# A change to a kernel

A Trainium2 kernel in raw Bass for eight cores. Each change is traced through the code before it is run; then its result is given, and at the end why.

## The inputs

From the reference program:

~~~python
D_MODEL = 2048
BATCH = 2
SEQ = 4096
DEPTH = 1
HEAD_DIM = 128
HEADS_PER_GROUP = 8
DILATED_GROUPS = ((128, 1), (512, 4), (2048, 16))
N_ATTN_GROUPS = len(DILATED_GROUPS)
ATTN_QKV = N_ATTN_GROUPS * HEADS_PER_GROUP * HEAD_DIM
ATTN_OUT = HEADS_PER_GROUP * HEAD_DIM
BLK = 128
ROPE_THETA = 500000.0
ROT_DIM = HEAD_DIM // 4
POOL_SIZES = (2, 4, 8, 16)
POOL_WIDTH = D_MODEL // 2
POOL_GROUP = POOL_WIDTH // len(POOL_SIZES)
IN_COLS = 3 * ATTN_QKV + ATTN_OUT + 2 * POOL_WIDTH + 2 * D_MODEL
NORM_EPS = 1e-6
kernel_name = "hybrid_dilated_attn_pool_gated_merge"
def setup_inputs(seed: int = 0) -> dict:
    key = jax.random.key(seed)
    ks = jax.random.split(key, 12)
    f = jnp.float32
    x = jax.random.normal(ks[0], (BATCH, SEQ, D_MODEL), f)
    norm_gain = 1.0 + 0.02 * jax.random.normal(ks[1], (D_MODEL,), f)
    w_in = jax.random.normal(ks[2], (D_MODEL, IN_COLS), f) * D_MODEL ** -0.5
    b_gates = 0.02 * jax.random.normal(ks[3], (2 * D_MODEL,), f)
    q_norm_gain = 1.0 + 0.02 * jax.random.normal(ks[4], (HEAD_DIM,), f)
    k_norm_gain = 1.0 + 0.02 * jax.random.normal(ks[5], (HEAD_DIM,), f)
    pool_maps = jax.random.normal(ks[6], (len(POOL_SIZES), POOL_GROUP, POOL_GROUP), f) * POOL_GROUP ** -0.5
    pool_scale = 1.0 + 0.1 * jax.random.normal(ks[7], (POOL_WIDTH,), f)
    w_branch_attn = jax.random.normal(ks[8], (ATTN_OUT, D_MODEL), f) * ATTN_OUT ** -0.5
    w_branch_pool = jax.random.normal(ks[9], (POOL_WIDTH, D_MODEL), f) * POOL_WIDTH ** -0.5
    w_out = jax.random.normal(ks[10], (D_MODEL, D_MODEL), f) * D_MODEL ** -0.5
    return {"x": x, "norm_gain": norm_gain, "w_in": w_in, "b_gates": b_gates,
            "q_norm_gain": q_norm_gain, "k_norm_gain": k_norm_gain,
            "pool_maps": pool_maps, "pool_scale": pool_scale,
            "w_branch_attn": w_branch_attn, "w_branch_pool": w_branch_pool, "w_out": w_out}
~~~

## The kernel

This version passes the check below. Parts that the changes do not touch are left out, as marked.

~~~python
import numpy as np
import concourse.bass as bass
import concourse.mybir as mybir
from concourse.bass_utils import run_bass_kernel_spmd
F32 = mybir.dt.float32
BF16 = mybir.dt.bfloat16
AF = mybir.ActivationFunctionType
ALU = mybir.AluOpType
D = 2048
KC = 16
TOWN = 1024
THALO = 2048
NTOK = TOWN + THALO
SEQ = 4096
EPS = 1e-6
NHEAD = 8
SQ128 = float(np.sqrt(128.0))
PRE = 16
CQ, CK, CV, CZA, CU, CZP, CG = 0, 3072, 6144, 9216, 10240, 11264, 12288
C_QG, C_KG, C_PS, C_BG, C_IC = 0, 1, 2, 10, 42
NCST = 42 + 64
M_A, M_B, M_C = 0, 512, 1024
NMSK = 1536
T_G = (0, 1152, 2688)
NTAB = 1152 + 1536 + 3072
class Buf:
    __slots__ = ("name", "w", "r")
    def __init__(self, name):
        self.name = name
        self.w = None
        self.r = {}
class Op:
    __slots__ = ("eng", "fn", "deps", "signal", "semval", "key", "seq", "isdma", "end")
class Sched:
    ENGS = ("pe", "act", "dve", "pool", "sp")
    def __init__(self, nc, sems):
        self.nc = nc
        self.sems = sems
        self.streams = {e: [] for e in self.ENGS}
        self.seqctr = {k: 0 for k in sems}
        self.semcnt = {k: 0 for k in sems}
        self.waited = {e: {k: 0 for k in sems} for e in self.ENGS}
        self.T = {e: 0.0 for e in self.ENGS}
        self.chan = {e: 0.0 for e in self.ENGS}
    def op(self, eng, fn, reads=(), writes=(), dsem=None, cost=0.2, kb=0, behind=()):
        o = Op()
        o.eng = eng
        o.fn = fn
        o.signal = False
        o.semval = None
        o.isdma = dsem is not None
        o.key = dsem if dsem is not None else eng
        o.seq = self.seqctr[o.key]
        self.seqctr[o.key] += 1
        deps = {}
        def add(d):
            if d is None or d is o:
                return
            cur = deps.get(d.key)
            if cur is None or cur.seq < d.seq:
                deps[d.key] = d
        for b in behind:
            add(b.w)
        for b in reads:
            add(b.w)
        for b in writes:
            add(b.w)
            for d in b.r.values():
                add(d)
        for b in reads:
            b.r[o.key] = o
        for b in writes:
            b.w = o
            b.r = {}
        o.deps = deps
        at = self.T[eng]
        for d in deps.values():
            if not (d.eng == "pe" and eng == "pe"):
                at = max(at, d.end + 0.1)
        if o.isdma:
            self.T[eng] = at + 0.1
            self.chan[eng] = max(self.chan[eng], at + 1.5) + kb / (270.0 if kb >= 1024 else 540.0)
            o.end = self.chan[eng] + 0.7
        else:
            self.T[eng] = at + cost
            o.end = at + cost + (0.25 if eng == "pe" else 0.05)
        self.streams[eng].append(o)
        return o
    def ready_at(self, reads, writes):
        at = 0.0
        for b in reads:
            if b.w is not None and b.w.key != "pe":
                at = max(at, b.w.end)
        for b in writes:
            if b.w is not None and b.w.key != "pe":
                at = max(at, b.w.end)
            for d in b.r.values():
                if d.key != "pe":
                    at = max(at, d.end)
        return at
    def emit(self):
# ... lines 102 to 104 left out
        for e in self.ENGS:
            for o in streams[e]:
# ... lines 107 to 111 left out
                for d in o.deps.values():
                    if d.eng == "pe" and o.eng == "pe" and not d.isdma:
                        continue
                    d.signal = True
# ... lines 116 to 125 left out
        def run(ename, eng):
            w = waited[ename]
            for o in streams[ename]:
                for k, d in o.deps.items():
                    if d.eng == "pe" and ename == "pe" and not d.isdma:
                        continue
                    if w[k] < d.semval:
# ... lines 133 to 141 left out
        with nc.Block() as block:
            @block.tensor
            def _(t):
                run("pe", t)
            @block.scalar
            def _(a):
                run("act", a)
            @block.vector
            def _(v):
                run("dve", v)
            @block.gpsimd
            def _(g):
                run("pool", g)
            @block.sync
            def _(s):
                run("sp", s)
class Ring:
    def __init__(self, tiles, name):
        self.t = tiles
        self.n = len(tiles)
        self.B = [Buf(f"{name}{i}") for i in range(self.n)]
        self.ctr = 0
        self.owner = [None] * self.n
    def next_free(self):
        return self.owner[self.ctr % self.n] is None
    def next_owner(self):
        return self.owner[self.ctr % self.n]
    def take(self, owner):
        i = self.ctr % self.n
        self.ctr += 1
        self.owner[i] = owner
        return i
    def free(self, i):
        self.owner[i] = None
class Cond:
    __slots__ = ("reads", "writes", "rings", "after", "heavy")
    def __init__(self, reads=(), writes=(), rings=(), after=(), heavy=0.0):
        self.heavy = heavy
        self.reads = reads
        self.writes = writes
        self.rings = rings
        self.after = after
class Task:
    def __init__(self, gen_fn):
        self.done = False
        self.cond = None
        self.gen = gen_fn(self)
class Tasks:
    MARGIN = 0.6
    def __init__(self, S):
        self.S = S
        self.live = []
    def spawn(self, gen_fn):
        t = Task(gen_fn)
        self.live.append(t)
        self.step(t)
        return t
    def step(self, t):
        try:
            t.cond = next(t.gen)
        except StopIteration:
            t.done = True
            self.live.remove(t)
    def when(self, t):
        c = t.cond
        at = self.S.ready_at(c.reads, c.writes) + self.MARGIN
        for r in c.rings:
            i = r.ctr % r.n
            at = max(at, self.S.ready_at((), (r.B[i],)) + self.MARGIN)
        return at
    def can(self, t):
        c = t.cond
        return all(a.done for a in c.after) and all(r.next_free() for r in c.rings)
    def ready(self, t):
        return self.can(t) and self.when(t) <= self.S.T["pe"]
    def force(self, t):
        c = t.cond
        for a in c.after:
            self.finish(a)
        for r in c.rings:
            while not r.next_free():
                self.force(r.next_owner())
        self.step(t)
    def finish(self, t):
        while not t.done:
            self.force(t)
    def acquire(self, ring):
        while not ring.next_free():
            self.force(ring.next_owner())
    def pump(self, n=2):
        T = self.S.T
        for _ in range(n):
            for t in self.live:
                if not t.cond.heavy and self.ready(t):
                    self.step(t)
                    break
            else:
                late = max(T["dve"], T["act"]) - T["pe"]
                for t in self.live:
                    if t.cond.heavy and late <= t.cond.heavy and self.ready(t):
                        self.step(t)
                        break
                else:
                    return
    def drain(self, which=None):
        def left():
            return [t for t in self.live if which is None or t in which]
        while left():
            ls = [t for t in left() if self.can(t)]
            if ls:
                t = min(ls, key=lambda x: self.when(x))
                self.step(t)
            else:
                self.force(left()[0])
def build_program(debug=False):
    nc = bass.Bass("TRN2", target_bir_lowering=False)
    xh = nc.dram_tensor("xh", [NTOK, D], F32, kind="ExternalInput").ap()
    w_in = nc.dram_tensor("w_in", [128 * 128, KC * 128], F32, kind="ExternalInput").ap()
    w_y = nc.dram_tensor("w_y", [16 * 128, 16 * 128], F32, kind="ExternalInput").ap()
    w_out = nc.dram_tensor("w_out", [4 * 128, KC * 512], F32, kind="ExternalInput").ap()
    pmaps = nc.dram_tensor("pmaps", [128, 8 * 256], F32, kind="ExternalInput").ap()
    gain = nc.dram_tensor("gain", [128, D], F32, kind="ExternalInput").ap()
    cst_d = nc.dram_tensor("cst", [128, NCST], F32, kind="ExternalInput").ap()
    idn_d = nc.dram_tensor("idn", [128, 128], F32, kind="ExternalInput").ap()
    msk_d = nc.dram_tensor("msk", [128, NMSK], F32, kind="ExternalInput").ap()
    tab_d = nc.dram_tensor("tab", [64, NTAB], F32, kind="ExternalInput").ap()
    out_d = nc.dram_tensor("out", [TOWN, D], F32, kind="ExternalOutput").ap()
    pt_d = nc.dram_tensor("pt_spill", [128, 8 * TOWN], BF16, kind="Internal").ap()
    from contextlib import ExitStack
    es = ExitStack()
    with es:
        base = ((int(nc.sbuf_base) + 63) // 64) * 64
        limit = int(nc.sbuf_top)
        pos = [base]
        def place(name, shape, dt, at=None):
            n = 1
            for s in shape[1:]:
                n *= s
            nbytes = n * (4 if dt == F32 else 2)
            if at is None:
                at = pos[0]
                pos[0] += ((nbytes + 31) // 32) * 32
                assert pos[0] <= limit, (name, pos[0], limit)
            assert at + nbytes <= limit, (name, at, nbytes, limit)
            return nc.alloc_sbuf_tensor_at("s_" + name, shape, dt, offset=at)
        class Zone:
            def __init__(self, at, size):
                self.at, self.end = at, at + size
            def put(self, name, shape, dt):
                n = 1
                for s in shape[1:]:
                    n *= s
                nbytes = n * (4 if dt == F32 else 2)
                t = place(name, shape, dt, at=self.at)
                self.at += ((nbytes + 31) // 32) * 32
                assert self.at <= self.end, (name, self.at, self.end)
                return t
        hTo = place("hTo", [128, KC, PRE + TOWN], BF16)
        hTo_at = pos[0] - KC * (PRE + TOWN) * 2
        hTh_at = pos[0]
        hTh = place("hTh", [128, KC, THALO], BF16)
        aT_at = pos[0]
        aT = place("aT", [128, NHEAD, TOWN], BF16)
        zs_t = [place(f"zs{i}", [128, TOWN], F32, at=aT_at + 4 * TOWN * 2 + i * TOWN * 4) for i in range(2)]
        NW = 4
        wr = place("wr", [128, NW, KC, 128], BF16)
        mskb = place("mskb", [128, NMSK], BF16)
        ident = place("ident", [128, 128], BF16)
        tab_at = pos[0]
        tab = place("tab", [64, NTAB], BF16)
        cst = place("cst", [128, NCST], F32)
        ones = place("ones", [128, 128], BF16)
        halfb = place("halfb", [128, 32], F32)
        stat = place("stat", [128, 3 * 24], F32)
        dfix = place("dfix", [128, 16], F32)
        sq_t = [place(f"sq{i}", [128, 512], BF16) for i in range(2)]
        rr_t = [place(f"rr{i}", [128, 512], F32) for i in range(2)]
        R_at = pos[0]
        R_size = limit - R_at
        zA = Zone(R_at, R_size)
        xt_t = [zA.put(f"xt{i}", [128, D], F32) for i in range(3)]
        xn_t = [zA.put(f"xn{i}", [128, D], BF16) for i in range(2)]
        gb = zA.put("gb", [128, D], F32)
        UW = PRE + TOWN
        uext0 = [zA.put(f"ua{i}", [128, UW], F32) for i in range(2)]
        zM = Zone(tab_at, NTAB * 2)
        pm = zM.put("pm", [128, 8, 256], BF16)
        uext1 = [zA.put("ub0", [128, UW], F32), zM.put("ub1", [128, UW], F32)]
        ptr_t = [zA.put(f"pt{i}", [128, TOWN], BF16) for i in range(2)]
        zB = Zone(R_at, R_size)
        vS2 = zB.put("vSc", [128, 24, 256], BF16)
        vS1 = zB.put("vSb", [128, 12, 256], BF16)
        kS = [None, None]
        qS = [None, None]
        rot_t = [None, None]
        kS[1] = zB.put("kS1", [128, 3072], BF16)
        qS[1] = zB.put("qS1", [128, 1024], BF16)
        rot_t[1] = zB.put("rot1", [64, 1024], BF16)
        E_t = [zB.put(f"E{i}", [128, 512], BF16) for i in range(3)]
        kS[0] = zB.put("kS0", [128, 3072], BF16)
        qS[0] = zB.put("qS0", [128, 1024], BF16)
        ND_t = [zB.put(f"ND{i}", [128, 2, TOWN], F32) for i in range(2)]
        rot_t[0] = zB.put("rot0", [64, 1024], BF16)
        vS_t = [vS1, vS2]
        zC = Zone(R_at, R_size)
        mT = zC.put("mT", [128, KC, TOWN], BF16)
        wo = [None] * 4
        wo[0] = zC.put("wo0", [128, KC, 512], BF16)
        zH = Zone(hTh_at, KC * THALO * 2)
        pT = zH.put("pT", [128, 8, TOWN], BF16)
        tg_at = zH.at
        tga_t = [zH.put(f"tga{i}", [128, TOWN], F32) for i in range(3)]
        tgp_t = [zH.put(f"tgp{i}", [128, TOWN], F32) for i in range(3)]
        wo[1] = zH.put("wo1", [128, KC, 512], BF16)
        zT = Zone(tg_at, 6 * TOWN * 4)
        xr_t = [zT.put(f"xr{i}", [128, 512], F32) for i in range(4)]
        ob_t = [zT.put(f"ob{i}", [128, 512], F32) for i in range(4)]
        wo[2] = place("wo2", [128, KC, 512], BF16, at=hTh_at)
        wo[3] = place("wo3", [128, KC, 512], BF16, at=hTo_at)
        def psb(name):
            return es.enter_context(nc.psum_tensor("p_" + name, [128, 512], F32))
        pp_t = [psb(f"pp{i}") for i in range(3)]
        pS = psb("pS")
        psc_t = [psb(f"psc{i}") for i in range(2)]
        pnd_t = [psb(f"pnd{i}") for i in range(2)]
        semnames = (["pe", "act", "dve", "pool", "sp"] + [f"dw{i}" for i in range(NW)]
                    + [f"dx{i}" for i in range(4)] + [f"dc{i}" for i in range(8)] + [f"dp{i}" for i in range(3)]
                    + [f"drot{i}" for i in range(4)] + [f"dwo{i}" for i in range(4)]
                    + [f"dr{i}" for i in range(4)] + [f"do{i}" for i in range(4)])
        sems = {k: es.enter_context(nc.semaphore("s_" + k)) for k in semnames}
        S = Sched(nc, sems)
        TK = Tasks(S)
        B_hO = [Buf(f"hO{i}") for i in range(9)]
        B_hH = [Buf(f"hH{i}") for i in range(16)]
        B_aT = [Buf(f"aT{h}") for h in range(NHEAD)]
        B_wr = [Buf(f"wr{i}") for i in range(NW)]
        B_msk, B_id, B_tab, B_cst, B_ones, B_halfb = (Buf("msk"), Buf("id"), Buf("tab"), Buf("cst"), Buf("ones"),
                                                      Buf("halfb"))
        pp = Ring(pp_t, "pp")
        psc = Ring(psc_t, "psc")
        pnd = Ring(pnd_t, "pnd")
        B_pS = Buf("pS")
        sq = Ring(sq_t, "sq")
        rr = Ring(rr_t, "rr")
        def inherit(new, olds):
            for o in olds:
                for d in [o.w] + list(o.r.values()):
                    if d is None:
                        continue
                    cur = new.r.get(d.key)
                    if cur is None or cur.seq < d.seq:
                        new.r[d.key] = d
        def mm(out, lhsT, rhs, start, stop, n, reads, writes):
            S.op("pe", lambda t: t.matmul(out, lhsT=lhsT, rhs=rhs, start=start, stop=stop),
                 reads=reads, writes=writes, cost=n / 2400.0 + 0.0025)
        def act(out, in_, func, n, reads, writes, **kw):
            S.op("act", lambda a: a.activation(out=out, in_=in_, func=func, **kw), reads=reads, writes=writes,
                 cost=0.18 + n * 0.00085)
        def acopy(out, in_, n, reads, writes):
            S.op("act", lambda a: a.copy(out=out, in_=in_), reads=reads, writes=writes, cost=0.17 + n * 0.00083)
        def tt(out, in0, in1, op, n, reads, writes, cost=None):
            S.op("dve", lambda v: v.tensor_tensor(out=out, in0=in0, in1=in1, op=op), reads=reads, writes=writes,
                 cost=cost if cost is not None else 0.16 + n * 0.00105)
        def stt(out, in0, scalar, in1, op0, op1, n, reads, writes, cost=None):
            S.op("dve", lambda v: v.scalar_tensor_tensor(out=out, in0=in0, scalar=scalar, in1=in1, op0=op0, op1=op1),
                 reads=reads, writes=writes, cost=cost if cost is not None else 0.16 + n * 0.00105)
        wctr = [0]
        def load_w(src, row0, behind=()):
            i = wctr[0] % NW
            wctr[0] += 1
            S.op("pool", lambda g: g.dma_start(out=wr[:, i], in_=src[row0:row0 + 128, :].rearrange(
                "p (k c) -> p k c", k=KC)), behind=behind, writes=[B_wr[i]], dsem=f"dw{i}", kb=1024)
            return i
        def load_wblock(col0, behind=()):
            return load_w(w_in, col0, behind)
        S.op("pool", lambda g: g.dma_start(out=ident[:], in_=idn_d), writes=[B_id], dsem="dc0", kb=64)
        B_gb = Buf("gb")
        S.op("act", lambda a: a.dma_start(out=cst[:], in_=cst_d), writes=[B_cst], dsem="dc2", kb=53)
        S.op("dve", lambda v: v.memset(ones[:], 1.0), writes=[B_ones])
        B_stat0 = Buf("stat")
        S.op("dve", lambda v: v.memset(stat[:], 0.0), writes=[B_stat0])
        tiles = [("o", i) for i in range(9)] + [("h", i) for i in (14, 13, 12)] + [("h", i) for i in range(12)]
        xt = Ring(xt_t, "xt")
        xn = Ring(xn_t, "xn")
        B_st = [Buf(f"st{j}") for j in range(24)]
        loaded = {}
        def issue_x(j):
            wh, ti = tiles[j]
            i = xt.take("x")
            loaded[j] = i
            if wh == "o" and ti == 8:
                inherit(B_x8, [xt.B[i]])
                S.op("sp", lambda s: s.dma_start(out=xt_t[i][0:16, :], in_=xh[NTOK - 16:NTOK, :]),
                     writes=[xt.B[i]], dsem=f"dx{i}", kb=128)
                S.op("sp", lambda s: s.dma_start(out=xt_t[i][16:128, :], in_=xh[THALO - 128:THALO - 16, :]),
                     writes=[B_x8], dsem="dx3", kb=896)
                return
            row = ti * 128 if wh == "h" else THALO - PRE + ti * 128
            S.op("sp", lambda s: s.dma_start(out=xt_t[i][:], in_=xh[row:row + 128, :]),
                 writes=[xt.B[i]], dsem=f"dx{i}", kb=1024)
        B_x8 = Buf("x8")
        issue_x(0)
        S.op("sp", lambda s: s.dma_start(out=gb[:], in_=gain), writes=[B_gb], dsem="dc1", kb=1024)
        issue_x(1)
        issue_x(2)
        w01 = [load_wblock(CU, [B_gb]), load_wblock(CU + 128, [xt.B[loaded[1]]])]
        XLATE = 4.0
        tile_task = {}
        tp_t = [p[:, :].bitcast(BF16) for p in pnd_t]
        def x_task(j):
            wh, ti = tiles[j]
            own = wh == "o"
            x8 = [B_x8] if own and ti == 8 else []
            def gen(me):
                yield Cond(after=[tile_front[j - 1]] if j else [])
                xi = loaded[j]
                c0 = 3 * j
                yield Cond(reads=[xt.B[xi]] + x8, rings=[xn], heavy=0.0 if own else XLATE)
                ni = xn.take(me)
                S.op("act", lambda a: a.activation(out=xn_t[ni][:], in_=xt_t[xi][:], func=AF.Square,
                                                   accum_out=stat[:, c0:c0 + 1]),
                     reads=[xt.B[xi], B_stat0] + x8, writes=[xn.B[ni], B_st[j]], cost=2.1)
                act(stat[:, c0 + 1:c0 + 2], stat[:, c0:c0 + 1], AF.Ln, 1, [B_st[j]], [B_st[j]], bias=float(D * EPS))
                act(stat[:, c0 + 2:c0 + 3], stat[:, c0 + 1:c0 + 2], AF.Exp, 1, [B_st[j]], [B_st[j]], scale=-0.5,
                    bias=float(0.5 * np.log(D)))
                stt(xn_t[ni][:], xt_t[xi][:], stat[:, c0 + 2:c0 + 3], gb[:], ALU.mult, ALU.mult, 2048,
                    [xt.B[xi], B_st[j], B_gb] + x8, [xn.B[ni]], cost=2.35)
                xt.free(xi)
                tile_front[j].done = True
                if j + 3 < 24:
                    if x8:
                        inherit(xt.B[xi], x8)
                    issue_x(j + 3)
                for half in range(2):
                    yield Cond(reads=[xn.B[ni], B_id], rings=[pnd], heavy=0.0 if own else XLATE)
                    pi = pnd.take(me)
                    for k8 in range(8):
                        kc = half * 8 + k8
                        S.op("pe", lambda t, kc=kc, k8=k8, pi=pi: t.transpose(
                            tp_t[pi][:, k8 * 128:(k8 + 1) * 128], xn_t[ni][:, kc * 128:(kc + 1) * 128], ident[:]),
                            reads=[xn.B[ni], B_id], writes=[pnd.B[pi]], cost=0.056)
                    ks = slice(half * 8, half * 8 + 8)
                    i_ap = tp_t[pi].rearrange("p (k c) -> p k c", c=128)
                    if not own:
                        parts = [(hTh[:, ks, ti * 128:ti * 128 + 128], i_ap, 1024, B_hH[ti])]
                    elif ti < 8:
                        parts = [(hTo[:, ks, ti * 128:ti * 128 + 128], i_ap, 1024, B_hO[ti])]
                    else:
                        parts = [(hTo[:, ks, TOWN:TOWN + PRE], i_ap[:, :, 0:16], 128, B_hO[8]),
                                 (hTh[:, ks, THALO - 128:THALO - 16], i_ap[:, :, 16:128], 896, B_hH[15])]
                    on_act = half == 0 and (not own or ti % 2 == 1)
                    for (o_ap, p_ap, n, bd) in parts:
                        if on_act:
                            acopy(o_ap, p_ap, n, [pnd.B[pi]], [bd])
                        else:
                            S.op("dve", lambda v, o_ap=o_ap, p_ap=p_ap: v.tensor_copy(out=o_ap, in_=p_ap),
                                 reads=[pnd.B[pi]], writes=[bd], cost=0.1 + n * 0.00058)
                    pnd.free(pi)
                xn.free(ni)
                if own and ti == 0:
                    acopy(hTh[:, :, THALO - PRE:THALO], hTo[:, :, 0:PRE], 256, [B_hO[0]], [B_hH[15]])
            return gen
        class Flag:
            def __init__(self):
                self.done = False
        tile_front = [Flag() for _ in range(24)]
        order_of = {t: j for j, t in enumerate(tiles)}
        xorder = []
        def need_tiles(keys):
            for j in sorted(order_of[k] for k in keys):
                while not tile_task[j].done:
                    ok = [t for t in xorder[:j + 1] if not t.done and TK.can(t)]
                    if ok:
                        TK.step(min(ok, key=lambda t: TK.when(t)))
                    else:
                        live = [t for t in xorder if not t.done]
                        TK.acquire(live[0].cond.rings[0])
        for j in range(24):
            t = TK.spawn(x_task(j))
            tile_task[j] = t
            xorder.append(t)
        B_pm = Buf("pm")
        def own_reads(lo, hi):
            return [B_hO[i] for i in range(lo // 128, (hi + 127) // 128)]
        def own_tiles(lo, hi):
            return [("o", i) for i in range(lo // 128, (hi + 127) // 128)]
        def project(wi, mov, n, hreads, me="main"):
            TK.acquire(pp)
            i = pp.take(me)
            for kc in range(KC):
                mm(pp_t[i][:, 0:n], wr[:, wi, kc, :], mov(kc), kc == 0, kc == KC - 1, n,
                   [B_wr[wi]] + hreads, [pp.B[i]])
                if kc % 4 == 3:
                    TK.pump()
            return i
        def proj_own(wi, lo, n):
            need_tiles(own_tiles(lo, lo + n))
            return project(wi, lambda kc: hTo[:, kc, lo:lo + n], n, own_reads(lo, lo + n))
        B_ua = [Buf("ua0"), Buf("ua1")]
        B_ub = [Buf("ub0"), Buf("ub1")]
        B_dfix = Buf("dfix")
        ptr = Ring(ptr_t, "pt")
        B_ptd = Buf("ptd")
        dT, B_dT = aT, B_aT
        msk_loaded = [False]
        def u_group(blk, wi, lo, n):
            i = proj_own(wi, lo, n)
            acopy(uext0[blk % 2][:, lo:lo + n], pp_t[i][:, 0:n], n, [pp.B[i]], [B_ua[blk % 2]])
            pp.free(i)
        def u_block(blk):
            wi = load_wblock(CU + blk * 128)
            for (lo, n) in ((0, 347), (347, 347), (694, 346)):
                u_group(blk, wi, lo, n)
            u_pool(blk)
        def u_pool(blk):
            gq = blk // 2
            ksz = 2 ** (gq + 1)
            ub = blk % 2
            u0, Bu0 = uext0[ub], B_ua[ub]
            cur, Bc = u0, Bu0
            sh = 1
            for step in range(gq + 1):
                nx, Bn = uext1[step % 2], B_ub[step % 2]
                lo = 2 * sh - 1
                tt(nx[:, lo:UW], cur[:, lo:UW], cur[:, lo - sh:UW - sh], ALU.add, UW - lo, [Bc], [Bn])
                cur, Bc = nx, Bn
                sh *= 2
            stt(dT[:, blk, :], cur[:, PRE:UW], 1.0 / ksz, u0[:, PRE:UW], ALU.mult, ALU.subtract, 1024,
                [Bc, Bu0], [B_dT[blk]])
            tt(dfix[:], cur[:, PRE:PRE + 16], cst[:, C_IC + 16 * gq:C_IC + 16 * gq + 16], ALU.mult, 16,
               [Bc, B_cst], [B_dfix])
            tt(dT[:, blk, 0:16], dfix[:], u0[:, PRE:PRE + 16], ALU.subtract, 16, [B_dfix, Bu0], [B_dT[blk]])
        def silu(i, ri):
            act(rr_t[ri][:], pp_t[i][:], AF.Exp, 512, [pp.B[i]], [rr.B[ri]], scale=-1.0)
            act(rr_t[ri][:], rr_t[ri][:], AF.Ln, 512, [rr.B[ri]], [rr.B[ri]], bias=1.0)
            act(rr_t[ri][:], rr_t[ri][:], AF.Exp, 512, [rr.B[ri]], [rr.B[ri]], scale=-1.0)
        def pool_map(eb2, m, pi_, s_ap, Bs):
            gq, half = eb2 // 2, eb2 % 2
            si = psc.take("map")
            for k2 in range(2):
                mm(psc_t[si][:], pm[:, 2 * gq + k2, 128 * half:128 * half + 128],
                   dT[:, 2 * gq + k2, 512 * m:512 * m + 512], k2 == 0, k2 == 1, 512,
                   [B_pm, B_dT[2 * gq + k2]], [psc.B[si]])
            stt(ptr_t[pi_][:, 512 * m:512 * m + 512], psc_t[si][:], cst[:, C_PS + eb2:C_PS + eb2 + 1],
                s_ap, ALU.mult, ALU.mult, 512, [psc.B[si], Bs, B_cst], [ptr.B[pi_]])
            psc.free(si)
            if m == 1:
                S.op("sp", lambda s: s.dma_start(out=pt_d[:, eb2 * TOWN:(eb2 + 1) * TOWN], in_=ptr_t[pi_][:]),
                     reads=[ptr.B[pi_]], writes=[B_ptd], dsem="dp0", kb=256)
                ptr.free(pi_)
        B_zs = [Buf("zs0"), Buf("zs1")]
        def z_early(eb2, wi, m):
            i = proj_own(wi, PRE + 512 * m, 512)
            TK.acquire(rr)
            ri = rr.take("main")
            silu(i, ri)
            tt(zs_t[eb2][:, 512 * m:512 * m + 512], pp_t[i][:], rr_t[ri][:], ALU.mult, 512, [pp.B[i], rr.B[ri]],
               [B_zs[eb2]])
            rr.free(ri)
            pp.free(i)
        def map_early(eb2):
            TK.acquire(ptr)
            pi_ = ptr.take("main")
            def gen(me):
                for m in range(2):
                    yield Cond(reads=[B_pm, B_dT[0], B_dT[1], B_zs[eb2]], rings=[psc])
                    pool_map(eb2, m, pi_, zs_t[eb2][:, 512 * m:512 * m + 512], B_zs[eb2])
            t = TK.spawn(gen)
            ptr.owner[pi_] = None if t.done else t
            early.append(t)
        early = []
        def zp_block(eb2):
            gq = eb2 // 2
            wi = load_wblock(CZP + eb2 * 128)
            pi_ = None
            for m in range(2):
                i = proj_own(wi, PRE + 512 * m, 512)
                if m == 0:
                    TK.acquire(ptr)
                    pi_ = ptr.take("main")
                def gen(me, i=i, m=m, pi_=pi_):
                    yield Cond(rings=[rr])
                    ri = rr.take(me)
                    silu(i, ri)
                    tt(rr_t[ri][:], pp_t[i][:], rr_t[ri][:], ALU.mult, 512, [pp.B[i], rr.B[ri]], [rr.B[ri]])
                    pp.free(i)
                    yield Cond(reads=[B_pm, B_dT[2 * gq], B_dT[2 * gq + 1]], rings=[psc])
                    pool_map(eb2, m, pi_, rr_t[ri][:], rr.B[ri])
                    rr.free(ri)
                t = TK.spawn(gen)
                pp.owner[i] = None if t.done else t
                ptr.owner[pi_] = None if t.done else t
        for j in range(9):
            need_tiles([("o", j)])
            if j == 3 or j == 4:
                w01.append(load_wblock(CZP + (j - 3) * 128, [xt.B[loaded[j]]]))
            if j:
                for blk in range(2):
                    u_group(blk, w01[blk], 128 * j - 128, 144 if j == 8 else 128)
            if j == 5 or j == 6:
                z_early(j - 5, w01[2 + j - 5], 0)
        S.op("pool", lambda g: g.dma_start(out=pm[:], in_=pmaps.rearrange("p (g e) -> p g e", g=8)),
             writes=[B_pm], dsem="dc3", kb=1024)
        u_pool(0)
        u_pool(1)
        for eb2 in range(2):
            z_early(eb2, w01[2 + eb2], 1)
            map_early(eb2)
        for gq in range(1, 4):
            if gq == 2:
                TK.finish(early[0])
                TK.finish(early[1])
                for i in range(4):
                    inherit(B_dT[4 + i], [B_zs[i // 2]])
            u_block(2 * gq)
            if gq == 1:
                S.op("pool", lambda g: g.dma_start(out=mskb[:], in_=msk_d), writes=[B_msk], dsem="dc4", kb=768)
            u_block(2 * gq + 1)
            zp_block(2 * gq)
            zp_block(2 * gq + 1)
        TK.drain()
        SEQ_G = ((1, 2, 0), (2, 1, 0), (1, 2, 0), (2, 1, 0))
        pre_v = (load_wblock(CV + SEQ_G[0][0] * 1024), load_wblock(CV + SEQ_G[0][0] * 1024 + 128))
        inherit(B_tab, [B_pm] + B_ub)
        S.op("pool", lambda g: g.dma_start(out=tab[:], in_=tab_d), writes=[B_tab], dsem="dc5", kb=768)
        B_kS = [Buf("kS0"), Buf("kS1")]
        B_qS = [Buf("qS0"), Buf("qS1")]
# ... lines 669 to 671 left out
        E = Ring(E_t, "E")
        B_ND = [Buf("ND0"), Buf("ND1")]
        p1 = xt.B + xn.B + [B_gb] + B_ua + B_ub + ptr.B
        for b in B_kS + B_qS + B_vS + rot.B + B_rot2 + E.B + B_ND:
            inherit(b, p1)
        def viewd(ap2, r):
            return ap2 if r == 1 else ap2.rearrange("p (l r) -> p r l", r=r)
        def halo_reads(lo, hi):
            return [B_hH[i] for i in range(lo // 128, (hi + 127) // 128)]
        def qk_groups(g, kind, u):
            ks, qs = kS[u], qS[u]
# ... lines 683 to 730 left out
        def rope_task(st, BD, ch, stts):
            c0, c1, t0 = ch
            n = c1 - c0
            def gen(me):
# ... lines 735 to 737 left out
                Ba, Bb = rot.B[ri], B_rot2[ri]
                S.op("sp", lambda s: s.dma_start(out=rt_[32:48, 0:n], in_=st[16:32, c0:c1]),
                     reads=[BD], writes=[Ba], dsem=f"drot{2 * ri}", kb=32)
                S.op("sp", lambda s: s.dma_start(out=rt_[48:64, 0:n], in_=st[0:16, c0:c1]),
                     reads=[BD], writes=[Bb], dsem=f"drot{2 * ri + 1}", kb=32)
                yield Cond(reads=[Ba, Bb], heavy=1.5)
                def tv(row):
                    if t0 is None:
                        return tab1[row:row + 32, :, 128:384]
                    return tab[row:row + 32, t0:t0 + n]
                def shp(a_):
                    return a_.rearrange("p (r l) -> p r l", r=4) if t0 is None else a_
# ... lines 750 to 753 left out
                tt(dv, dv, shp(rt_[0:32, 0:n]), ALU.add, n, [BD, Ba], [BD], cost=cst_)
                rot.free(ri)
            return TK.spawn(gen)
        def proj_qk(kind, g, h, u):
            st = kS[u] if kind == "k" else qS[u]
            BD = B_kS[u] if kind == "k" else B_qS[u]
# ... lines 760 to 762 left out
            for (wh, lo, n, r, dst) in qk_groups(g, kind, u):
                if wh == "h":
                    i = project(wi, lambda kc: hTh[:, kc, lo:lo + n], n, halo_reads(lo, lo + n))
                else:
                    i = proj_own(wi, PRE + lo, n)
                def gen(me, i=i, n=n, r=r, dst=dst):
# ... lines 769 to 773 left out
                    mm(pS[:, 0:n], ones[:], sq_t[si][:, 0:n], True, True, n, [sq.B[si], B_ones], [B_pS])
                    sq.free(si)
                    act(rr_t[ri][:, 0:n], pS[:, 0:n], AF.Ln, n, [B_pS], [rr.B[ri]], bias=float(128 * EPS))
                    act(rr_t[ri][:, 0:n], rr_t[ri][:, 0:n], AF.Exp, n, [rr.B[ri]], [rr.B[ri]], scale=-0.5)
                    stt(dst, viewd(pp_t[i][:, 0:n], r), cst[:, gcol:gcol + 1], viewd(rr_t[ri][:, 0:n], r),
                        ALU.mult, ALU.mult, n, [pp.B[i], rr.B[ri], B_cst], [BD], cost=0.2 + n * 0.0016)
                    rr.free(ri)
                    pp.free(i)
                t = TK.spawn(gen)
                pp.owner[i] = None if t.done else t
                stts.append(t)
            return [rope_task(st, BD, ch, stts) for ch in rope_chunks(g, kind)]
        def v_tiles(g):
            res = []
            if g == 0:
                res.append((lambda kc: hTh[:, kc, 1920:2048], [B_hH[15]]))
                for t in range(8):
                    res.append((lambda kc, t=t: hTo[:, kc, PRE + 128 * t:PRE + 128 * t + 128], B_hO[t:t + 2]))
            elif g == 1:
                for r in range(4):
                    res.append((lambda kc, r=r: hTh[:, kc, 1536 + r:2048:4], B_hH[12:16]))
                    for t in range(2):
                        res.append((lambda kc, r=r, t=t: hTo[:, kc, PRE + 512 * t + r:PRE + 512 * t + 512:4],
                                    B_hO[4 * t:4 * t + 5]))
            else:
                for r in range(16):
                    res.append((lambda kc, r=r: hTh[:, kc, r:2048:16], B_hH))
                for r in range(8):
                    res.append((lambda kc, r=r: hTo[:, kc, PRE + r:PRE + 1024:8], B_hO))
            return res
        def proj_v(g, hp, vi):
# ... lines 805 to 811 left out
            for t0 in range(0, len(tl), 2):
# ... lines 813 to 815 left out
                for c, (lhs, hr) in enumerate(grp):
                    for kc in range(KC):
                        mm(pp_t[i][:, 256 * c:256 * c + 256], lhs(kc), wr[:, w0:w0 + 2, kc, :], kc == 0,
                           kc == KC - 1, 256, [B_wr[w0], B_wr[w1]] + list(hr), [pp.B[i]])
                        if kc % 8 == 7:
                            TK.pump()
                n = 256 * len(grp)
                acopy(vS_t[vi][:, t0:t0 + len(grp), :], pp_t[i][:, 0:n].rearrange("p (t c) -> p t c", c=256), n,
                      [pp.B[i]], [B_vS[vi]])
                pp.free(i)
        MA = mskb[:, M_A:M_A + 512]
        MB = mskb[:, M_B:M_B + 512]
        MC = mskb[:, M_C:M_C + 512]
# ... lines 829 to 879 left out
        def attention(g, h, u, vi, first, last, ropes):
            batches, numview, pview = attn_batches(g, h, u, vi)
            Bk, Bq, Bv = B_kS[u], B_qS[u], B_vS[vi]
            NDs, BN = ND_t[h % 2], B_ND[h % 2]
            prev = [last_attn[0]] if last_attn[0] is not None else []
            def gen(me):
                est = {}
                def s_cond():
                    return Cond(reads=[Bk, Bq], rings=[psc, E], heavy=1.5)
                def s_stage(bi):
                    sc, mask, pv = batches[bi]
                    si = psc.take(me)
                    for (kap, qap, e0, nq) in sc:
                        mm(psc_t[si][:, e0:e0 + nq], kap, qap, True, True, nq, [Bk, Bq], [psc.B[si]])
                    ei = E.take(me)
                    est[bi] = ei
                    act(E_t[ei][:], psc_t[si][:], AF.Exp, 512, [psc.B[si]], [E.B[ei]], scale=SQ128)
                    psc.free(si)
                    tt(E_t[ei][:], E_t[ei][:], mask, ALU.mult, 512, [E.B[ei], B_msk], [E.B[ei]], cost=0.42)
                def p_cond(bi):
                    return Cond(reads=[E.B[est[bi]], Bv], rings=[pnd], heavy=1.5)
                def p_stage(bi):
# ... lines 902 to 904 left out
                    P = pnd_t[pi_]
# ... lines 906 to 919 left out
                    else:
                        tt(numview(bi), pview(P[:]), numview(bi), ALU.add, 512, [pnd.B[pi_], BN], [BN], cost=0.75)
                    pnd.free(pi_)
                    E.free(ei)
                yield Cond(after=prev + ropes)
                seq = [("s", 0), ("s", 1), ("s", 2), ("p", 0), ("s", 3), ("p", 1), ("p", 2), ("p", 3)]
# ... lines 926 to 940 left out
        def proj_z(h):
            wi = load_wblock(CZA + h * 128)
            NDs, BN = ND_t[h % 2], B_ND[h % 2]
            for m in range(2):
                i = proj_own(wi, PRE + 512 * m, 512)
                def gen(me, i=i, m=m):
                    ms = slice(512 * m, 512 * m + 512)
                    yield Cond(rings=[rr])
                    ri = rr.take(me)
                    act(rr_t[ri][:], pp_t[i][:], AF.Exp, 512, [pp.B[i]], [rr.B[ri]], scale=-1.0)
                    act(rr_t[ri][:], rr_t[ri][:], AF.Ln, 512, [rr.B[ri]], [rr.B[ri]], bias=1.0)
                    act(rr_t[ri][:], rr_t[ri][:], AF.Exp, 512, [rr.B[ri]], [rr.B[ri]], scale=-1.0)
                    tt(rr_t[ri][:], pp_t[i][:], rr_t[ri][:], ALU.mult, 512, [pp.B[i], rr.B[ri]], [rr.B[ri]])
                    pp.free(i)
                    yield Cond(reads=[BN], after=[attn_of[h]])
                    tt(aT[:, h, ms], NDs[:, 0, ms], rr_t[ri][:], ALU.mult, 512, [BN, rr.B[ri]], [B_aT[h]])
                    rr.free(ri)
                t = TK.spawn(gen)
                pp.owner[i] = None if t.done else t
# ... lines 960 to 983 left out
        tgp = Ring(tgp_t, "tgp")
        B_mT = [Buf(f"mT{i}") for i in range(KC)]
        B_wo = [Buf(f"wo{i}") for i in range(4)]
        xr = Ring(xr_t, "xr")
        ob = Ring(ob_t, "ob")
        for b in [B_pT, B_wo[1]] + tga.B + tgp.B:
            inherit(b, B_hH)
        S.op("sp", lambda s: s.dma_start(out=pT[:], in_=pt_d.rearrange("p (e t) -> p e t", e=8)),
             reads=[B_ptd], writes=[B_pT], dsem="dp1", kb=2048)
        S.op("dve", lambda v: v.tensor_scalar_mul(out=halfb[:], in0=cst[:, C_BG:C_BG + 32], scalar1=0.5),
             reads=[B_cst], writes=[B_halfb])
        tg_of = {}
        def gates(db):
            ai, pi_ = tga.take("main"), tgp.take("main")
            tg_of[db] = (ai, pi_)
            for which, ring, ti in ((0, tga, ai), (1, tgp, pi_)):
                wi = load_wblock(CG + which * D + db * 128)
                bcol = which * KC + db
                for m in range(2):
                    i = proj_own(wi, PRE + 512 * m, 512)
                    act(ring.t[ti][:, 512 * m:512 * m + 512], pp_t[i][:], AF.Tanh, 512, [pp.B[i], B_halfb],
                        [ring.B[ti]], bias=halfb[:, bcol:bcol + 1], scale=0.5)
                    pp.free(i)
        def load_wo(cg, piece):
            S.op("pool", lambda g: g.dma_start(
                out=wo[cg][:, 4 * piece:4 * piece + 4, :],
                in_=w_out[cg * 128:(cg + 1) * 128, piece * 2048:(piece + 1) * 2048].rearrange(
                    "p (k c) -> p k c", k=4)), writes=[B_wo[cg]], dsem=f"dwo{cg}", kb=1024)
        def merge(db):
            wi = load_w(w_y, db * 128)
            ai, pi_ = tg_of[db]
            for m in range(2):
                ms = slice(512 * m, 512 * m + 512)
                for k0, src, Bs, ring, tg, ti in ((0, aT, B_aT, psc, tga, ai), (8, pT, [B_pT] * 8, pnd, tgp, pi_)):
                    bi = ring.take("main")
                    for h in range(8):
                        mm(ring.t[bi][:], wr[:, wi, k0 + h, :], src[:, h, ms], h == 0, h == 7, 512,
                           [B_wr[wi], Bs[h]], [ring.B[bi]])
                    stt(tg.t[ti][:, ms], tg.t[ti][:, ms], 1.0, ring.t[bi][:], ALU.add, ALU.mult, 512,
                        [tg.B[ti], ring.B[bi]], [tg.B[ti]])
                    ring.free(bi)
            tt(mT[:, db, :], tga_t[ai][:], tgp_t[pi_][:], ALU.add, 1024, [tga.B[ai], tgp.B[pi_]], [B_mT[db]])
            tga.free(ai)
            tgp.free(pi_)
        gates(0)
        proj_z(6)
# ... lines 1030 to 1035 left out
        pieces = [(0, p) for p in range(4)] + [(1, p) for p in range(4)]
        for db in range(KC):
            merge(db)
            if db + 2 < KC:
                gates(db + 2)
            if db >= 2 and pieces:
# ... lines 1042 to 1051 left out
        for cg in range(4):
            cs = slice(512 * cg, 512 * cg + 512)
            for tt_ in range(8):
                ts_ = slice(128 * tt_, 128 * tt_ + 128)
                xi = xr.take("main")
                xr.free(xi)
                S.op("act", lambda a, xi=xi, tt_=tt_, cs=cs: a.dma_start(
                    out=xr_t[xi][:], in_=xh[THALO + 128 * tt_:THALO + 128 * tt_ + 128, cs]),
                    writes=[xr.B[xi]], dsem=f"dr{xi}", kb=256)
                P, BP = banks[n_out % 4]
                n_out += 1
                for db in range(KC):
                    mm(P[:], mT[:, db, ts_], wo[cg][:, db, :], db == 0, db == KC - 1, 512, [B_mT[db], B_wo[cg]], [BP])
                oi = ob.take("main")
                ob.free(oi)
                stt(ob_t[oi][:], P[:], 0.5, xr_t[xi][:], ALU.mult, ALU.add, 512, [BP, xr.B[xi]], [ob.B[oi]])
                S.op("sp", lambda s, oi=oi, ts_=ts_, cs=cs: s.dma_start(out=out_d[ts_, cs], in_=ob_t[oi][:]),
                     reads=[ob.B[oi]], dsem=f"do{oi}", kb=256)
        S.emit()
    return nc
# ... lines 1072 to 1114 left out
_NC_CACHE = {}
def kernel(x, norm_gain, w_in, b_gates, q_norm_gain, k_norm_gain, pool_maps, pool_scale,
# ... lines 1117 to 1126 left out
    idn = np.eye(128, dtype=np.float32)
    if "nc" not in _NC_CACHE:
        _NC_CACHE["nc"] = build_program()
    nc = _NC_CACHE["nc"]
# ... lines 1131 to 1154 left out
~~~

## The check

Each version is built for the chip and then run in the instruction-level simulator with its race detector on. The run must end, and the outputs must be finite and agree with the reference within bounds. A version can fail by a data race, a semaphore race, a deadlock, NaN or inf, wrong values, a read of memory that it has not written, or a refusal by the build. The simulator fills memory that was never written with NaN and refuses most reads of bytes that still belong to an earlier tile. The race detector takes semaphore waits and drains, with what follows from them, as order. Queue order serves between TensorE's matmuls and transposes, except in the row-tile case below; on another engine it does not order a compute instruction's write after an earlier compute instruction's read, whatever the distance. It also counts as data races, when nothing orders them, two engines on one PSUM bank and 32-partition quadrant, reads included; two matmuls from different row tiles of one tiling mode into one bank and quadrant; and two Pool instructions in which different Q7 cores both read or both write the same 16 partitions, the cores being counted from each operand's start partition. A wait on an engine's compute instruction covers its earlier compute instructions. Most reads of SBUF or PSUM bytes last written under another tensor's name are refused, padding included.

## Change 1, to the kernel above

~~~diff
--- before.py
+++ after.py
@@ -365,7 +365,7 @@
         psc_t = [psb(f"psc{i}") for i in range(2)]
         pnd_t = [psb(f"pnd{i}") for i in range(2)]
         semnames = (["pe", "act", "dve", "pool", "sp"] + [f"dw{i}" for i in range(NW)]
-                    + [f"dx{i}" for i in range(4)] + [f"dc{i}" for i in range(8)] + [f"dp{i}" for i in range(3)]
+                    + [f"dx{i}" for i in range(4)] + ["dt"] + [f"dc{i}" for i in range(8)] + [f"dp{i}" for i in range(3)]
                     + [f"drot{i}" for i in range(4)] + [f"dwo{i}" for i in range(4)]
                     + [f"dr{i}" for i in range(4)] + [f"do{i}" for i in range(4)])
         sems = {k: es.enter_context(nc.semaphore("s_" + k)) for k in semnames}
@@ -472,6 +472,13 @@
                     if x8:
                         inherit(xt.B[xi], x8)
                     issue_x(j + 3)
+                if not own:
+                    for kc in range(KC):
+                        S.op("sp", lambda s, kc=kc: s.dma_start_transpose(
+                            out=hTh[:, kc, ti * 128:ti * 128 + 128], in_=xn_t[ni][:, kc * 128:kc * 128 + 128]),
+                            reads=[xn.B[ni]], writes=[B_hH[ti]], dsem="dt", kb=32)
+                    xn.free(ni)
+                    return
                 for half in range(2):
                     yield Cond(reads=[xn.B[ni], B_id], rings=[pnd], heavy=0.0 if own else XLATE)
                     pi = pnd.take(me)
~~~

### Trace

1. Hunks.
 - Hunk 1 (`semnames`): adds one semaphore `"dt"`; `Sched` gets a sequence counter, a count and a waited entry for it.
 - Hunk 2 (`x_task`): for tiles with `not own`, 16 SP transposing DMAs move `xn_t[ni]` slices [128,128] into `hTh[:, kc, ti*128:+128]`. They read `xn.B[ni]`, write `B_hH[ti]` and use key `dt`. Then come `xn.free(ni)` and `return`. The PE transposes into `pnd` and the ACT/DVE copies no longer run for halo tiles.

2. Which tiles? `tiles` has 9 own entries (j = 0..8), then h14, h13, h12 (j = 9, 10, 11), then h0..h11 (j = 12..23). So there are 15 halo tiles and 240 transposes. Tile 8 fills `B_hH[15]` by the old route, as its `own` is true.

3. Are operands legal? Source and destination are bf16 SBUF, 128 partitions, issued from SP, which is HWDGE. The Trainium skill (DMA page) asks for a 2-byte dtype, partitions in multiples of 16, an SBUF destination and 32-byte alignment. `base` is rounded to 64; hTo takes 16*1040*2 = 33280 bytes, a multiple of 32; a kc row is 4096 bytes and a tile 256 bytes. Every start is aligned. All transposes come from the one SP stream, so the two-stream corruption rule is not met. The method name itself cannot be checked in the printed lines.

4. Are the values right? `hTh[d, kc, token]` receives xn[token, kc*128+d], the layout the deleted PE route gave. All 16 kc are written, so no column of the tile remains unwritten.

5. Does the generator break the task logic? The last Cond before the transposes has `rings=[xn]`; `return` gives StopIteration and `t.done`. `xn.free(ni)` precedes it. In `need_tiles`, the earliest live task has its flag satisfied, so it can step. Emission follows a legal topological order: on SP, `issue_x(j + 3)` and then the transposes wait for stt(j), and nothing earlier on DVE or ACT waits for them. No cycle appears.

6. What orders the transposes within one tile? `for b in writes: add(b.w)` makes transpose kc depend on transpose kc-1, the previous writer of `B_hH[ti]`, key `dt`. `run` skips only PE-on-PE deps. Taking the usual 16 per DMA (the counting lines of `emit` are left out), SP waits 16 before the second transpose, up to 240 before the sixteenth of tile j=9. Those waits count everything issued so far, so they are exact.

7. What about between tiles? The xn ring has 2 slots: j=9 takes slot 1, j=10 slot 0, j=11 slot 1. The first transpose of j=10 writes `B_hH[13]`, a different Buf, and reads `xn.B[0]`, last written by stt(10) on DVE. Its deps hold no `dt` op. Does stt(10) come after the sixteenth transpose of j=9 by another path? stt(10) follows Square(10), which waits for slot 0's readers from j=8: PE transposes. SP's `issue_x(13)` in between waits on the xt slot's ACT, DVE and dx ops. None is `dt`. So, as far as these go, the seventeenth `dt` DMA can be in flight beside the sixteenth.

8. Who waits at 256? Square(11) on ACT writes `xn.B[1]`, whose `r["dt"]` is the sixteenth transpose, so ACT waits `dt` >= 256. The sixteenth takes the count from 240 to 256 in steps; the seventeenth can add to the same count meanwhile. The same DMA page says that two DMAs in flight sharing one semaphore let such a wait pass on the later one's early increments, and that one queue does not give completion order. With 8 from each, 256 would be reached while the sixteenth still reads xn slot 1. Nothing in step 7 closes this.

9. Does it recur? j=11's first transpose needs stt(11), after the 256 wait, yet its deps hold no `dt` op that would order it after j=10's last (512). Square(12) waits 512, and nothing in those deps keeps j=11's first from incrementing meanwhile. The pattern repeats through j=23. PE reads of `B_hH` wait on `dt` likewise. By contrast `dp0` is closed by the shared `B_ptd` writer, which chains each DMA to the last.

10. Weighing: operands, layout and scheduling hold as far as printed. The fault is the shared `dt`: the wait for one tile's last transpose can be met by the next tile's first. It is present in the dependency structure on every schedule; overwriting xn early is only its consequence. The forecast is a semaphore race, with refusal of the transpose call a lesser possibility.

Verdict before the run: it fails with a semaphore race (chance of passing: 6 in 100).

### Result

The version failed with a semaphore race.

~~~text
SemaphoreRace: Activation (I-11305) waits for semaphore $113 s_dt >= 768, which can be met by SP (I-16150) (incremented it to 528), SP (I-16152) (incremented it to 544), SP (I-16154) (incremented it to 560), SP (I-16156) (incremented it to 576), SP (I-16158) (incremented it to 592), SP (I-16160) (incremented it to 608), SP (I-16162) (incremented it to 624), SP (I-16164) (incremented it to 640), SP (I-16166) (incremented it to 656), SP (I-16168) (incremented it to 672), SP (I-16170) (incremented it to 688), SP (I-16172) (incremented it to 704), SP (I-16174) (incremented it to 720), SP (I-16176) (incremented it to 736), SP (I-16178) (incremented it to 752), SP (I-16180) (incremented it to 768) and also by SP (I-16150) (incremented it to 528), SP (I-16152) (incremented it to 544), SP (I-16154) (incremented it to 560), SP (I-16156) (incremented it to 576), SP (I-16158) (incremented it to 592
~~~

## Trying a fix

Steps 8 and 9 found it. The wait for `s_dt` >= 768 fits Square(13) waiting for tile 11's sixteen transposes, counted 528 to 768. The text is cut inside the alternatives; tile 12's first transpose, which would take `dt` to 784, is likely among them. One key per xn slot separates adjacent tiles.

~~~diff
--- before.py
+++ after.py
@@ -366,5 +366,5 @@
         pnd_t = [psb(f"pnd{i}") for i in range(2)]
         semnames = (["pe", "act", "dve", "pool", "sp"] + [f"dw{i}" for i in range(NW)]
-                    + [f"dx{i}" for i in range(4)] + ["dt"] + [f"dc{i}" for i in range(8)] + [f"dp{i}" for i in range(3)]
+                    + [f"dx{i}" for i in range(4)] + [f"dt{i}" for i in range(2)] + [f"dc{i}" for i in range(8)] + [f"dp{i}" for i in range(3)]
                     + [f"drot{i}" for i in range(4)] + [f"dwo{i}" for i in range(4)]
                     + [f"dr{i}" for i in range(4)] + [f"do{i}" for i in range(4)])
@@ -477,5 +477,5 @@
                         S.op("sp", lambda s, kc=kc: s.dma_start_transpose(
                             out=hTh[:, kc, ti * 128:ti * 128 + 128], in_=xn_t[ni][:, kc * 128:kc * 128 + 128]),
-                            reads=[xn.B[ni]], writes=[B_hH[ti]], dsem="dt", kb=32)
+                            reads=[xn.B[ni]], writes=[B_hH[ti]], dsem=f"dt{ni}", kb=32)
                     xn.free(ni)
                     return
~~~

On `dt{ni}`, tile j+2's first transpose follows stt(j+2), which follows Square(j+2), which waits for tile j's sixteenth. Every later increment therefore follows the counted ones, for PE waits too, and `B_hH[ti]` chains the sixteen within a tile. `inherit` keeps both keys. The patch costs one more semaphore and adds no cycle. The remaining risk is a fault in the transposes or left-out consumers that the race hid. Chance of passing: 88 in 100.

The patched version passed the check.

The run confirms that the build, values and semaphore order pass with `dt{ni}` and all 240 transposes kept; the patched version was not run on a chip. The patch cures the fault and adds no dependency between operations. An instruction that needs tiles of both slots now waits on two counts where it waited on one. It gives up nothing of the change beyond one more semaphore. The two hunks belong together, since the keys must be declared. The printed lines show no other place to mend.

## Why change 1 failed

The deciding rule is on the Trainium skill's DMA page: with two DMAs in flight on one semaphore, a wait may pass on the later one's early increments. Before the change these lines were protected because PE read `xn` and ACT or DVE wrote `hTh`; a wait on an engine's compute instruction covers its earlier compute instructions.

A chip could give wrong results too: Square could overwrite xn while a transpose reads it, and TensorE's wait on `B_hH` could pass early. That corruption is not run.

The trace in hindsight. The forecast was right, and by the true cause. Steps 7 to 9 decided it: the Squares wait on the shared count, and the printed report is on such a wait, for 768 and not for step 8's 256. The recounts hold: 9 own and 15 halo tiles, 240 transposes, 33280 bytes, slots 1, 0, 1, and 8 + 8 increments reaching 256.

The message reports a later wait than step 8's 256; it is the same pattern that step 9 carries on. Why that one is reported is not printed. Step 6 assumed 16 per DMA with `emit` left out; the printed counts confirm it. Step 3's doubt about the method name is settled: the call was built here, and the patched version, which keeps it, passed.

To carry over. When compute copies become DMAs that share one completion semaphore, check for every wait that each DMA on that semaphore which the wait does not count is ordered after that wait, or after the increments that it counts. A chain through one tile's buffer does not order DMAs of different tiles.
